# A change to a kernel

A Trainium2 kernel in Tile. Each change is traced through the code before it is run; then its result is given, and at the end why.

## The reference

~~~python
import jax, jax.numpy as jnp
from jax import lax
import numpy as np
D_MODEL = 2048
BATCH = 1
SEQ = 256
DEPTH = 2
N_MIXERS = 2
N_A_LAYERS = (DEPTH + 1) // 2
N_B_LAYERS = DEPTH // 2
BRANCH_WIDTH = D_MODEL
SGU_CHUNK = 128
SGU_GROUPS = 16
SGU_GROUP_WIDTH = BRANCH_WIDTH // SGU_GROUPS
MOBA_HEADS = 16
MOBA_HEAD_DIM = BRANCH_WIDTH // MOBA_HEADS
MOBA_BLOCK = 256
MOBA_TOP_K = 3
MOBA_Q_CHUNK = 16
PLE_DIM = 256
LN_EPS = 1e-5
DEEPNORM_ALPHA = (2 * DEPTH) ** 0.25
DEEPNORM_BETA = (8 * DEPTH) ** -0.25
kernel_name = "hybrid_sgu_moba_deepnorm_ple"
def layer_norm(x, g, b):
    xf = x.astype(jnp.float32)
    mu = jnp.mean(xf, axis=-1, keepdims=True)
    var = jnp.mean(jnp.square(xf - mu), axis=-1, keepdims=True)
    y = (xf - mu) * lax.rsqrt(var + LN_EPS)
    return (y * g.astype(jnp.float32) + b.astype(jnp.float32)).astype(x.dtype)
def sgu_mixer(x, w_in, v_g, v_b, w_s, b_s):
    B, S, _ = x.shape
    W = BRANCH_WIDTH
    h = x @ w_in
    uv = jax.nn.gelu(h[..., :2 * W])
    z = h[..., 2 * W:]
    u, v = uv[..., :W], uv[..., W:]
    v = layer_norm(v, v_g, v_b)
    nc = S // SGU_CHUNK
    v = v.reshape(B, nc, SGU_CHUNK, SGU_GROUPS, SGU_GROUP_WIDTH)
    causal = jnp.tril(jnp.ones((SGU_CHUNK, SGU_CHUNK), dtype=bool))
    w_causal = jnp.where(causal[None], w_s, jnp.zeros_like(w_s))
    s = jnp.einsum('gts,bnsgc->bntgc', w_causal, v) + b_s.T[None, None, :, :, None]
    s = s.reshape(B, S, W)
    return u * s * jax.nn.silu(z)
def moba_mixer(x, w_in):
    B, S, _ = x.shape
    H, hd, BLK, QC = MOBA_HEADS, MOBA_HEAD_DIM, MOBA_BLOCK, MOBA_Q_CHUNK
    h = x @ w_in
    q, k, v, z = jnp.split(h, 4, axis=-1)
    def heads(t):
        return t.reshape(B, S, H, hd).transpose(0, 2, 1, 3)
    q = heads(q) * (hd ** -0.5)
    k, v = heads(k), heads(v)
    nb = -(-S // BLK)
    pad = ((0, 0), (0, 0), (0, nb * BLK - S), (0, 0))
    k_blocks = jnp.pad(k, pad).reshape(B, H, nb, BLK, hd)
    v_blocks = jnp.pad(v, pad).reshape(B, H, nb, BLK, hd)
    k_mean = jnp.mean(k_blocks, axis=3)
    n_sel = min(MOBA_TOP_K, nb)
    blk_ids = jnp.arange(nb)
    b_ix = jnp.arange(B)[:, None, None, None]
    h_ix = jnp.arange(H)[None, :, None, None]
    neg_inf = jnp.float32(-jnp.inf)
    def chunk(c):
        q0 = c * QC
        qc = lax.dynamic_slice_in_dim(q, q0, QC, axis=2)
        own = q0 // BLK
        gate = jnp.einsum('bhqd,bhnd->bhqn', qc, k_mean).astype(jnp.float32)
        gate = jnp.where((blk_ids < own)[None, None, None, :], gate, neg_inf)
        _, idx = lax.top_k(gate, n_sel)
        slot_valid = jnp.repeat(jnp.arange(n_sel) < own, BLK)
        k_sel = k_blocks[b_ix, h_ix, idx].reshape(B, H, QC, n_sel * BLK, hd)
        v_sel = v_blocks[b_ix, h_ix, idx].reshape(B, H, QC, n_sel * BLK, hd)
        s_sel = jnp.einsum('bhqd,bhqkd->bhqk', qc, k_sel).astype(jnp.float32)
        s_sel = jnp.where(slot_valid[None, None, None, :], s_sel, neg_inf)
        k_own = lax.dynamic_slice_in_dim(k_blocks, own, 1, axis=2)[:, :, 0]
        v_own = lax.dynamic_slice_in_dim(v_blocks, own, 1, axis=2)[:, :, 0]
        s_own = jnp.einsum('bhqd,bhkd->bhqk', qc, k_own).astype(jnp.float32)
        q_pos = q0 + jnp.arange(QC)
        k_pos = own * BLK + jnp.arange(BLK)
        s_own = jnp.where((k_pos[None, :] <= q_pos[:, None])[None, None], s_own, neg_inf)
        probs = jax.nn.softmax(jnp.concatenate([s_sel, s_own], axis=-1), axis=-1).astype(v.dtype)
        o = jnp.einsum('bhqk,bhqkd->bhqd', probs[..., :n_sel * BLK], v_sel)
        o = o + jnp.einsum('bhqk,bhkd->bhqd', probs[..., n_sel * BLK:], v_own)
        return o
    out = lax.map(chunk, jnp.arange(S // QC))
    out = out.transpose(1, 0, 3, 2, 4).reshape(B, S, H * hd)
    return out * jax.nn.silu(z)
def setup_inputs(seed: int = 0) -> dict:
    key = jax.random.key(seed)
    ks = jax.random.split(key, 14)
    D, W = D_MODEL, BRANCH_WIDTH
    f32 = jnp.float32
    x = jax.random.normal(ks[0], (BATCH, SEQ, D), f32)
    p = jax.random.normal(ks[1], (DEPTH, BATCH, SEQ, PLE_DIM), f32)
    w_in_a = jax.random.normal(ks[2], (N_A_LAYERS, D, 3 * W), f32) * D ** -0.5
    sgu_norm_g = 1.0 + 0.05 * jax.random.normal(ks[3], (N_A_LAYERS, W), f32)
    sgu_norm_b = 0.05 * jax.random.normal(ks[4], (N_A_LAYERS, W), f32)
    w_s = jax.random.normal(ks[5], (N_A_LAYERS, SGU_GROUPS, SGU_CHUNK, SGU_CHUNK), f32) * SGU_CHUNK ** -0.5
    b_s = 1.0 + 0.1 * jax.random.normal(ks[6], (N_A_LAYERS, SGU_GROUPS, SGU_CHUNK), f32)
    w_in_b = jax.random.normal(ks[7], (N_B_LAYERS, D, 4 * W), f32) * D ** -0.5
    w_out = jax.random.normal(ks[8], (DEPTH, W, D), f32) * (W ** -0.5 * DEEPNORM_BETA)
    ln_g = 1.0 + 0.05 * jax.random.normal(ks[9], (DEPTH, D), f32)
    ln_b = 0.05 * jax.random.normal(ks[10], (DEPTH, D), f32)
    w_ple_gate = jax.random.normal(ks[11], (DEPTH, D, D), f32) * D ** -0.5
    w_ple_proj = jax.random.normal(ks[12], (DEPTH, PLE_DIM, D), f32) * PLE_DIM ** -0.5
    return {"x": x, "p": p, "w_in_a": w_in_a, "sgu_norm_g": sgu_norm_g,
            "sgu_norm_b": sgu_norm_b, "w_s": w_s, "b_s": b_s, "w_in_b": w_in_b,
            "w_out": w_out, "ln_g": ln_g, "ln_b": ln_b,
            "w_ple_gate": w_ple_gate, "w_ple_proj": w_ple_proj}
def reference(x, p, w_in_a, sgu_norm_g, sgu_norm_b, w_s, b_s, w_in_b,
              w_out, ln_g, ln_b, w_ple_gate, w_ple_proj):
    for i in range(DEPTH):
        j = i // N_MIXERS
        if i % N_MIXERS == 0:
            y = sgu_mixer(x, w_in_a[j], sgu_norm_g[j], sgu_norm_b[j], w_s[j], b_s[j])
        else:
            y = moba_mixer(x, w_in_b[j])
        y = y @ w_out[i]
        x = layer_norm(DEEPNORM_ALPHA * x + y, ln_g[i], ln_b[i])
        x = x + jax.nn.sigmoid(x @ w_ple_gate[i]) * (p[i] @ w_ple_proj[i])
    return x
_drawn_inputs = setup_inputs
def setup_inputs(seed=0):
    import zlib
    import numpy as np
    out = dict(_drawn_inputs(seed))
    spreads = {}
    factors = {'sgu_norm_g': 23.188, 'sgu_norm_b': 22.864, 'b_s': 5.06}
    for name, (base, spread) in spreads.items():
        noise = np.random.default_rng([zlib.crc32(name.encode()), seed]).standard_normal(out[name].shape)
        drawn = base * np.exp(spread * noise) if base else spread * noise
        out[name] = __import__('jax').numpy.asarray(drawn.astype(out[name].dtype))
    for name, factor in factors.items():
        out[name] = (out[name] * factor).astype(out[name].dtype)
    return out
~~~

## The kernel

This version passes the check below.

~~~python
from contextlib import ExitStack
import concourse.bass as bass
import concourse.tile as tile
from concourse import mybir
from concourse._compat import with_exitstack
from concourse.masks import make_identity
F32 = mybir.dt.float32
F32R = mybir.dt.float32r
AF = mybir.ActivationFunctionType
ALU = mybir.AluOpType
P = 128
D = 2048
S = 256
KT = D // P
NM = S // P
NS = D // 512
PLE = 256
DEPTH = 2
EPS = 1e-5
ALPHA = (2 * DEPTH) ** 0.25
HD = 128
QK_SCALE = HD ** -0.5
MASKED = -3.0e38
AHEAD = 2
WARM = 8
PP_AHEAD = (1, 2)
PP_BEFORE = 3
PP_MID = 5
PARTS = 2
NT4 = 21
NT2 = 18
def f32(ap):
    return ap.bitcast(F32)
@with_exitstack
def decoder_trunk(ctx: ExitStack, tc: tile.TileContext, xT, pT, wv_a, wu_a, wz_a, w_sT, b_s,
                  wv_b, wqkz_b, w_out, w_gate, w_proj, cols, out):
    nc = tc.nc
    consts = ctx.enter_context(tc.tile_pool(name="consts", bufs=1))
    wpool = ctx.enter_context(tc.tile_pool(name="wpool", bufs=3))
    act = ctx.enter_context(tc.tile_pool(name="act", bufs=1))
    small = ctx.enter_context(tc.tile_pool(name="small", bufs=4))
    psum = ctx.enter_context(tc.tile_pool(name="psum", bufs=8, space=bass.MemoryType.PSUM))
    def t2(name):
        return act.tile([P, 512], F32, name=name, tag="t2", bufs=NT2)
    def t4(name):
        return act.tile([P, 1024], F32R, name=name, tag="t4", bufs=NT4)
    def bank(name):
        return psum.tile([P, 512], F32, name=name, tag="bank", bufs=8)
    def in2(t):
        return t.rearrange("p (i s) -> p i s", i=2)
    def split(src, n="s", g=2):
        t = t4(n).rearrange("p (g h s) -> p g h s", g=g, h=2)
        src = src.rearrange("p (g s) -> p g s", g=g)
        nc.scalar.activation(t[:, :, 0, :], src, AF.Copy)
        nc.vector.tensor_sub(t[:, :, 1, :], src, f32(t[:, :, 0, :]))
        return t
    def of_two(t):
        return [t[:, i] for i in range(2)]
    chunks = [wv_a[k] for k in range(KT)] + [wu_a[f] for f in range(KT)] + [wz_a[f] for f in range(KT)]
    for i in range(DEPTH):
        if i == 1:
            chunks += [wv_b[h, c] for h in range(2) for c in range(KT // 2)]
            chunks += [wqkz_b[j * KT + h] for h in range(KT) for j in range(2)]
            chunks += [wqkz_b[2 * KT + f] for f in range(KT)]
        chunks += [w_out[i, f] for f in range(KT)]
        chunks += [w_proj[i, h] for h in range(2)]
        chunks += [w_gate[i, f] for f in range(KT)]
    ready = []
    taken = [0]
    def load_weights():
        src = chunks[len(ready)]
        hi = wpool.tile([P, D], F32R, name="wh", tag="wh")
        lo = wpool.tile([P, D], F32R, name="wl", tag="wl")
        parts = 4 if len(ready) < 3 else PARTS
        n = D // parts
        for i in range(parts):
            c = slice(i * n, (i + 1) * n)
            raw = wpool.tile([P, D // PARTS], F32, name="wr", tag="wr", bufs=4)[:, 0:n]
            nc.sync.dma_start(raw, src[:, c])
            nc.scalar.activation(hi[:, c], raw, AF.Copy)
            nc.vector.tensor_sub(lo[:, c], raw, f32(hi[:, c]))
        ready.append((hi, lo))
    def weights(ahead=AHEAD):
        while len(ready) < min(taken[0] + 1 + ahead, len(chunks)):
            load_weights()
        taken[0] += 1
        hl, ready[taken[0] - 1] = ready[taken[0] - 1], None
        return hl
    ident = consts.tile([P, P], F32, name="ident")
    make_identity(nc, ident)
    ones = consts.tile([P, P], F32R, name="ones")
    nc.gpsimd.memset(f32(ones), 1.0)
    avg = consts.tile([P, P], F32R, name="avg")
    nc.gpsimd.memset(f32(avg), 1.0 / D)
    half = consts.tile([P, NM], F32, name="half")
    nc.gpsimd.memset(half, -0.5)
    col = consts.tile([P, 6, KT], F32, name="col")
    nc.gpsimd.dma_start(col, cols)
    causal = consts.tile([P, 3, P], F32, name="causal")
    nc.gpsimd.memset(causal, 0.0)
    for b in (0, 2):
        nc.gpsimd.affine_select(out=causal[:, b, :], in_=causal[:, b, :], pattern=[[-1, P]],
                                compare_op=ALU.is_ge, fill=MASKED, base=0, channel_multiplier=1)
    later = []
    def at(units, f, *args):
        later.append([units, f, args])
    def tick():
        due = [t for t in later if t[0] <= 1]
        later[:] = [[n - 1, f, a] for n, f, a in later if n > 1]
        for _, f, a in due:
            f(*a)
    def column_units(n, xs, step=KT):
        ps = [bank("f") for _ in range(n)]
        ws_ = []
        for k0 in range(0, KT, step):
            for u in range(n):
                if k0 == 0:
                    ws_.append([t.rearrange("p (k c) -> p k c", k=KT) for t in weights()])
                wh, wl = ws_[u]
                for k in range(k0, k0 + step):
                    hh = (ps[u], wh[:, k, :], xs[k].rearrange("p h s -> p (h s)"))
                    lh = (ps[u][:, 0:S], wl[:, k, :], xs[k][:, 0, :])
                    for j, m in enumerate((hh, lh) if k < KT - 1 else (lh, hh)):
                        nc.tensor.matmul(*m, start=k == 0 and j == 0, stop=k == KT - 1 and j == 1,
                                         skip_group_check=True)
                if k0 + step == KT:
                    tick()
        return ps
    def halves_sum(o, ps):
        nc.scalar.activation(o, ps[:, 0:S], AF.Copy)
        nc.vector.tensor_add(o, o, ps[:, S:2 * S])
    def row_unit(banks, ks, xs, order=None):
        NN = len(banks[0])
        wh, wl = (t.rearrange("p (k n c) -> p k n c", k=len(ks), n=NN) for t in weights())
        def three(i, m, ns):
            k = ks[i]
            c = slice(m * P, (m + 1) * P)
            xh, xl = xs[k][:, 0, c], xs[k][:, 1, c]
            for n in ns:
                nc.tensor.matmul(banks[m][n], xh, wh[:, i, n, :], start=k == 0, stop=False)
                nc.tensor.matmul(banks[m][n], xh, wl[:, i, n, :], start=False, stop=False)
            for n in ns:
                nc.tensor.matmul(banks[m][n], xl, wh[:, i, n, :], start=False, stop=k == KT - 1)
        if order:
            for m, n in order:
                for i in range(len(ks)):
                    three(i, m, [n])
        else:
            for i in range(len(ks)):
                for m in range(NM):
                    three(i, m, range(NN))
        tick()
    warm = bank("warm")
    for _ in range(WARM):
        nc.tensor.matmul(warm[:, 0:P], ident, ident, start=True, stop=True)
    xs = [None] * KT
    def load_x(k):
        raw = t2("xr")
        nc.sync.dma_start(in2(raw), xT[:, k:k + 2, :])
        xs[k:k + 2] = of_two(split(raw, "x"))
    ws, bs, q4 = [None] * 4, [None] * 4, [None] * 4
    def load_mixing(j):
        raw = t2("wsr")
        c = slice(j * 512, (j + 1) * 512)
        nc.sync.dma_start(raw, w_sT[:, c])
        nc.gpsimd.affine_select(out=raw, in_=raw, pattern=[[0, 4], [1, P]], compare_op=ALU.is_ge,
                                fill=0.0, base=0, channel_multiplier=-1)
        ws[j] = split(raw, "ws", 4)
        bs[j] = t2("bs")
        nc.sync.dma_start(bs[j], b_s[c].partition_broadcast(P))
    def mixing_bias(j):
        rp = bank("rs")
        rp4 = rp.rearrange("p (g t) -> p g t", g=4)
        nc.tensor.matmul(rp4, ones, ws[j][:, :, 0, :], start=True, stop=False)
        nc.tensor.matmul(rp4, ones, ws[j][:, :, 1, :], start=False, stop=True)
        q4[j] = t2("q4")
        for i in range(4):
            c = slice(i * P, (i + 1) * P)
            nc.vector.scalar_tensor_tensor(q4[j][:, c], rp[:, c], col[:, 1, 4 * j + i:4 * j + i + 1],
                                           bs[j][:, c], op0=ALU.mult, op1=ALU.add)
    load_x(0)
    for j in range(4):
        at(5 + 2 * j, load_mixing, j)
    vb = [[bank("v") for _ in range(NS)] for _ in range(NM)]
    for k in range(KT):
        row_unit(vb, (k,), xs, [(m, n) for m in range(NM) for n in range(NS)] if k == KT - 1 else None)
        if k % 2 == 0 and k + 2 < KT:
            load_x(k + 2)
    v = [[None] * NS for _ in range(NM)]
    vst = small.tile([P, NM, NS, 6], F32, name="vst")
    vmv = small.tile([P, NM, 2], F32, name="vmv")
    vs = [[None] * NS for _ in range(NM)]
    for m in range(NM):
        for n in range(NS):
            v[m][n] = t2("v")
            nc.scalar.activation(v[m][n], vb[m][n], AF.Gelu_apprx_tanh)
            nc.vector.bn_stats(vst[:, m, n, :], v[m][n])
        nc.vector.bn_aggr(vmv[:, m, :], vst[:, m])
    vrs = small.tile([P, NM], F32, name="vrs")
    nc.vector.tensor_scalar(vrs, vmv[:, :, 1], EPS, None, op0=ALU.add)
    nc.gpsimd.tensor_tensor(vrs, vrs, half, op=ALU.pow)
    def norm_v(n):
        for m in range(NM):
            nc.vector.tensor_scalar(v[m][n], v[m][n], vmv[:, m, 0:1], vrs[:, m:m + 1],
                                    op0=ALU.subtract, op1=ALU.mult)
            vs[m][n] = split(v[m][n], "vn", 1)[:, 0]
    us = [None] * (KT // 2)
    def spatial(f):
        s = t2("s")
        for i in range(2):
            g = 2 * f + i
            sp = bank("sp").rearrange("p (m h t) -> p m h t", m=NM, h=2)
            w = ws[g // 4][:, g % 4]
            for m in range(NM):
                vh, vl = (vs[m][g // 4][:, j, (g % 4) * P:(g % 4 + 1) * P] for j in range(2))
                nc.tensor.matmul(sp[:, m], vh, w, start=True, stop=False, skip_group_check=True)
                nc.tensor.matmul(sp[:, m, 0, :], vl, w[:, 0, :], start=False, stop=True,
                                 skip_group_check=True)
            q = q4[g // 4][:, (g % 4) * P:(g % 4 + 1) * P]
            o = s[:, i * S:(i + 1) * S].rearrange("p (m t) -> p m t", m=NM)
            nc.vector.scalar_tensor_tensor(o, sp[:, :, 0, :], col[:, 0, g:g + 1],
                                           q[:, None, :].to_broadcast([P, NM, P]), op0=ALU.mult, op1=ALU.add)
            nc.vector.scalar_tensor_tensor(o, sp[:, :, 1, :], col[:, 0, g:g + 1], o,
                                           op0=ALU.mult, op1=ALU.add)
        nc.vector.tensor_mul(us[f], us[f], s)
    def feature_pairs(emit, xs, first=1):
        for j in range(KT // 2):
            t = t2("fp")
            ps = []
            if j == 0 and first > 1:
                ps = column_units(2, xs, first)
            for i in range(2):
                b = ps[i] if ps else column_units(1, xs)[0]
                halves_sum(t[:, i * S:(i + 1) * S], b)
            emit(j, t)
    for n in range(NS):
        at(2 * n + 1, norm_v, n)
        at(2 * n + 2, mixing_bias, n)
    for f in range(KT // 2):
        at(2 * f + 5, spatial, f)
    def gelu_u(j, t):
        nc.scalar.activation(t, t, AF.Gelu_apprx_tanh)
        us[j] = t
    feature_pairs(gelu_u, xs)
    def gated(o):
        br = []
        def emit(j, t):
            nc.scalar.activation(t, t, AF.Silu)
            nc.vector.tensor_mul(t, t, o[j])
            br.extend(of_two(split(t, "b")))
        feature_pairs(emit, xs)
        return br
    br = gated(us)
    def after(i, br, R):
        ps_ = t2("pr")
        nc.sync.dma_start(in2(ps_), pT[i])
        pk = of_two(split(ps_, "p"))
        acc = t2("acc")
        sd, sq = acc[:, 0:S], acc[:, S:2 * S]
        def rows(f):
            return R[f // 2][:, (f % 2) * S:(f % 2 + 1) * S]
        def residual(f, ps):
            r = rows(f)
            nc.vector.scalar_tensor_tensor(r, r, ALPHA, ps[:, 0:S], op0=ALU.mult, op1=ALU.add)
            nc.vector.tensor_add(r, r, ps[:, S:2 * S])
        def center(f, q):
            nc.vector.tensor_sub(rows(f), rows(f), shift)
            nc.scalar.activation(q, rows(f), AF.Square)
        def gather(f):
            q = t2("q")[:, 0:S]
            center(f, sq if f == 0 else q)
            if f == 0:
                nc.vector.tensor_copy(sd, rows(0))
            else:
                nc.vector.tensor_add(sd, sd, rows(f))
                nc.vector.tensor_add(sq, sq, q)
        acc0 = t2("acc0")
        c0 = acc0[:, 0:S]
        shift = acc0[:, S:2 * S]
        H = KT // 2
        for f in range(H):
            if f % 2 == 0:
                pair_ = column_units(2, br, 8) if f == 0 else None
            ps = pair_[f] if f < 2 else column_units(1, br)[0]
            residual(f, ps)
            if f == 1:
                nc.vector.tensor_add(c0, rows(0), rows(1))
            elif f:
                nc.vector.tensor_add(c0, c0, rows(f))
        ch = t4("ch")
        nc.scalar.activation(ch[:, 0:S], c0, AF.Copy)
        nc.vector.tensor_sub(ch[:, S:2 * S], c0, f32(ch[:, 0:S]))
        for f in range(H, KT):
            ps = column_units(1, br)[0]
            if f == H:
                cb = bank("cb")
                nc.tensor.matmul(cb[:, 0:S], avg, ch[:, 0:S], start=True, stop=False)
                nc.tensor.matmul(cb[:, 0:S], avg, ch[:, S:2 * S], start=False, stop=True)
                nc.scalar.activation(shift, cb[:, 0:S], AF.Copy, scale=2.0)
            residual(f, ps)
            if f < KT - 1:
                gather(f - H)
                if f == KT - 2:
                    gather(H - 1)
                gather(f)
        q = t2("q")[:, 0:S]
        center(KT - 1, q)
        ah = split(acc, "ah", 1)[:, 0]
        dh = t4("dh").rearrange("p (h d s) -> p h d s", h=2, d=2)
        for d, src in enumerate((rows(KT - 1), q)):
            nc.scalar.activation(dh[:, 0, d, :], src, AF.Copy)
            nc.vector.tensor_sub(dh[:, 1, d, :], src, f32(dh[:, 0, d, :]))
        pp = []
        wp = []
        def embed(j):
            if j % 4 == 0:
                wp[:] = [t.rearrange("p (k c) -> p k c", k=2) for t in weights(PP_AHEAD[j // 4])]
            wh, wl = wp
            ps = bank("pp")
            for u in range(2):
                o = ps[:, u * S:(u + 1) * S]
                c = slice(((2 * j + u) % 8) * P, ((2 * j + u) % 8 + 1) * P)
                for k in range(2):
                    nc.tensor.matmul(o, wh[:, k, c], pk[k][:, 0, :], start=k == 0, stop=False)
                    nc.tensor.matmul(o, wh[:, k, c], pk[k][:, 1, :], start=False, stop=False)
                    nc.tensor.matmul(o, wl[:, k, c], pk[k][:, 0, :], start=False, stop=k == 1)
            pp.append(t2("pp"))
            nc.scalar.activation(pp[j], ps, AF.Copy)
        st = bank("st")
        for j in range(PP_BEFORE):
            embed(j)
        nc.tensor.matmul(st, avg, ah[:, 0, :], start=True, stop=False)
        nc.tensor.matmul(st, avg, ah[:, 1, :], start=False, stop=False)
        for h in range(2):
            nc.tensor.matmul(st, avg, dh[:, h].rearrange("p d s -> p (d s)"), start=False, stop=h == 1)
        mr = t2("mr")
        mu, var = mr[:, 0:S], mr[:, S:2 * S]
        nc.scalar.activation(mu, st[:, 0:S], AF.Copy)
        nc.scalar.activation(var, mu, AF.Square)
        nc.vector.scalar_tensor_tensor(var, st[:, S:2 * S], EPS, var, op0=ALU.add, op1=ALU.subtract)
        rv = small.tile([P, NM], F32, name="rv")
        diag = t2("diag")[:, 0:S]
        for m in range(NM):
            c = slice(m * P, (m + 1) * P)
            nc.vector.scalar_tensor_tensor(diag[:, c], var[:, c], 1.0, ident, op0=ALU.mult, op1=ALU.mult,
                                           accum_out=rv[:, m:m + 1])
        nc.gpsimd.tensor_tensor(rv, rv, half, op=ALU.pow)
        for m in range(NM):
            nc.vector.tensor_scalar(diag[:, m * P:(m + 1) * P], ident, rv[:, m:m + 1], None, op0=ALU.mult)
        for j in range(PP_BEFORE, PP_MID):
            embed(j)
        rb = bank("rb")
        nc.tensor.matmul(rb[:, 0:S], f32(ones), diag, start=True, stop=True)
        rstd = rb[:, 0:S]
        gcol, bcol = 2 + 2 * i, 3 + 2 * i
        xn = []
        def norm_pair(j):
            r2 = in2(R[j])
            nc.vector.tensor_sub(r2, r2, mu[:, None, :].to_broadcast([P, 2, S]))
            nc.vector.tensor_mul(r2, r2, rstd[:, None, :].to_broadcast([P, 2, S]))
            for u in range(2):
                k = 2 * j + u
                nc.scalar.activation(r2[:, u, :], r2[:, u, :], AF.Identity, scale=col[:, gcol, k:k + 1],
                                     bias=col[:, bcol, k:k + 1])
            xn.extend(of_two(split(R[j], "xn")))
        for j in range(KT // 2):
            norm_pair(j)
            if PP_MID + j < KT // 2:
                embed(PP_MID + j)
        xo = []
        def emit(j, t):
            for c in ([slice(0, 512)] if i < DEPTH - 1 else [slice(0, S), slice(S, 2 * S)]):
                nc.scalar.activation(t[:, c], t[:, c], AF.Sigmoid)
                nc.vector.tensor_mul(t[:, c], t[:, c], pp[j][:, c])
                nc.vector.tensor_add(R[j][:, c], R[j][:, c], t[:, c])
            if i < DEPTH - 1:
                xo.extend(of_two(split(R[j], "x2")))
            else:
                for u in range(2):
                    nc.sync.dma_start(out[(2 * j + u) * P:(2 * j + u + 1) * P, :], R[j][:, u * S:(u + 1) * S])
        feature_pairs(emit, xn, 4)
        return xo
    x0 = [t2("x0") for _ in range(KT // 2)]
    for j in range(KT // 2):
        nc.sync.dma_start(in2(x0[j]), xT[:, 2 * j:2 * j + 2, :])
    xs = after(0, br, x0)
    vk = [[None] * NS for _ in range(NM)]
    order = [(m, n) for m in range(NM) for n in range(2)]
    for h in range(2):
        banks = [[bank("y") for _ in range(2)] for _ in range(NM)]
        for c in range(KT // 2):
            row_unit(banks, (2 * c, 2 * c + 1), xs, order if c == KT // 2 - 1 else None)
        for m, n in order:
            vk[m][2 * h + n] = split(banks[m][n], "vk", 1)[:, 0]
    oT = [None] * (KT // 2)
    blocks = (slice(0, P), slice(P, 3 * P))
    w3 = slice(0, 3 * P)
    def scores(h, qk):
        qh, ql = qk[:, 0, 0, :], qk[:, 0, 1, :]
        kh, kl = qk[:, 1, 0, :], qk[:, 1, 1, :]
        c0, c1 = slice(0, P), slice(P, S)
        sc = bank("sc")
        o = sc.rearrange("p (a b) -> p a b", b=P)[:, 0:4:3, :]
        nc.tensor.matmul(o, qh[:, c0], qk[:, 1, :, c0], start=True, stop=False, skip_group_check=True)
        nc.tensor.matmul(sc[:, c0], ql[:, c0], kh[:, c0], start=False, stop=True, skip_group_check=True)
        o = sc[:, blocks[1]]
        nc.tensor.matmul(o, qh[:, c1], kh, start=True, stop=False, skip_group_check=True)
        nc.tensor.matmul(o, qh[:, c1], kl, start=False, stop=False, skip_group_check=True)
        nc.tensor.matmul(o, ql[:, c1], kh, start=False, stop=True, skip_group_check=True)
        s = t2("sm")
        nc.vector.tensor_add(s[:, w3], sc[:, w3], causal.rearrange("p a b -> p (a b)"))
        nc.vector.tensor_add(s[:, c0], s[:, c0], sc[:, 3 * P:4 * P])
        mx = small.tile([P, NM], F32, name="mx")
        sm = small.tile([P, NM], F32, name="sum")
        for m in range(NM):
            nc.vector.tensor_reduce(mx[:, m:m + 1], s[:, blocks[m]], axis=mybir.AxisListType.X, op=ALU.max)
        nc.vector.tensor_scalar(mx, mx, -QK_SCALE, None, op0=ALU.mult)
        for m in range(NM):
            nc.scalar.activation(s[:, blocks[m]], s[:, blocks[m]], AF.Exp, scale=QK_SCALE,
                                 bias=mx[:, m:m + 1], accum_out=sm[:, m:m + 1])
        nc.vector.reciprocal(sm, sm)
        for m in range(NM):
            nc.vector.tensor_scalar(s[:, blocks[m]], s[:, blocks[m]], sm[:, m:m + 1], None, op0=ALU.mult)
        at(2, probs, h, s)
    def probs(h, s):
        tp = bank("pt")
        for b in range(3):
            nc.tensor.transpose(tp[:, b * P:(b + 1) * P], s[:, b * P:(b + 1) * P], ident)
        p = t4("pb").rearrange("p (h s) -> p h s", h=2)
        nc.scalar.activation(p[:, 0, w3], tp[:, w3], AF.Copy)
        nc.vector.tensor_sub(p[:, 1, w3], tp[:, w3], f32(p[:, 0, w3]))
        at(1, values, h, p)
    def values(h, p):
        ov = bank("ov")
        hc = slice((h % 4) * HD, (h % 4 + 1) * HD)
        c0, c1 = slice(0, S), slice(2 * P, 3 * P)
        vh, vl = (vk[0][h // 4][:, j, hc] for j in range(2))
        nc.tensor.matmul(ov[:, 0:S], vh, p[:, 0, c0], start=True, stop=False, skip_group_check=True)
        nc.tensor.matmul(ov[:, 0:S], vh, p[:, 1, c0], start=False, stop=False, skip_group_check=True)
        nc.tensor.matmul(ov[:, 0:S], vl, p[:, 0, c0], start=False, stop=True, skip_group_check=True)
        vh, vl = (vk[1][h // 4][:, j, hc] for j in range(2))
        nc.tensor.matmul(ov[:, S:2 * S].rearrange("p (h s) -> p h s", h=2), vh, p[:, :, c1],
                         start=True, stop=False, skip_group_check=True)
        nc.tensor.matmul(ov[:, S:S + P], vl, p[:, 0, c1], start=False, stop=True, skip_group_check=True)
        if h % 2 == 0:
            oT[h // 2] = t2("o")
        o = oT[h // 2][:, (h % 2) * S:(h % 2 + 1) * S]
        nc.scalar.activation(o, ov[:, 0:S], AF.Copy)
        for a in (2, 3):
            nc.vector.tensor_add(o[:, P:S], o[:, P:S], ov[:, a * P:(a + 1) * P])
    def head(h, t):
        at(1, scores, h, split(t, "qk"))
    for h in range(KT):
        t = t2("qk")
        for j in range(2):
            halves_sum(t[:, j * S:(j + 1) * S], column_units(1, xs)[0])
        head(h, t)
    br = gated(oT)
    after(1, br, x0)
def kernel(x, p, w_in_a, sgu_norm_g, sgu_norm_b, w_s, b_s, w_in_b, w_out, ln_g, ln_b,
           w_ple_gate, w_ple_proj):
    import numpy as np
    import concourse.bacc as bacc
    from concourse.bass_utils import run_bass_kernel_spmd
    def lay(a):
        return np.ascontiguousarray(np.asarray(a))
    def by_column(w):
        w = np.asarray(w)
        return lay(w.reshape(w.shape[0] // P, P, w.shape[1] // P, P).transpose(2, 1, 0, 3)).reshape(
            w.shape[1] // P, P, -1)
    def by_half(w):
        w = np.asarray(w)
        return lay(w.reshape(w.shape[0] // (2 * P), 2, P, 2, D // 2).transpose(3, 0, 2, 1, 4)).reshape(
            2, w.shape[0] // (2 * P), P, D)
    x, p, w_in_a, w_in_b = (np.asarray(a) for a in (x, p, w_in_a, w_in_b))
    wa, wb = w_in_a[0], w_in_b[0]
    def tiles_of(a):
        a = np.asarray(a)
        return a.reshape(-1, KT, P).transpose(2, 0, 1)
    ln_g, ln_b = np.asarray(ln_g), np.asarray(ln_b)
    vecs = np.stack([np.asarray(sgu_norm_g)[0], np.asarray(sgu_norm_b)[0], ln_g[0], ln_b[0], ln_g[1], ln_b[1]])
    arrays = {
        "xT": lay(x[0].T.reshape(KT, P, S).transpose(1, 0, 2)),
        "pT": lay(p[:, 0].transpose(0, 2, 1).reshape(DEPTH, PLE // P, P, S).transpose(0, 2, 1, 3)),
        "wv_a": lay(wa[:, D:2 * D].reshape(KT, P, D)),
        "wu_a": by_column(wa[:, :D]),
        "wz_a": by_column(wa[:, 2 * D:]),
        "w_sT": lay(np.asarray(w_s)[0].transpose(2, 0, 1).reshape(P, KT * P)),
        "b_s": lay(np.asarray(b_s)[0].reshape(-1)),
        "wv_b": by_half(wb[:, 2 * D:3 * D]),
        "wqkz_b": by_column(np.concatenate([wb[:, :2 * D], wb[:, 3 * D:]], axis=1)),
        "w_out": np.stack([by_column(w) for w in np.asarray(w_out)]),
        "w_gate": np.stack([by_column(w) for w in np.asarray(w_ple_gate)]),
        "w_proj": np.stack([by_half(w)[:, 0] for w in np.asarray(w_ple_proj)]),
        "cols": lay(tiles_of(vecs)),
    }
    nc = bacc.Bacc("TRN2", target_bir_lowering=False, num_devices=1)
    args = [nc.dram_tensor(f"in_{k}", a.shape, mybir.dt.from_np(a.dtype), kind="ExternalInput").ap()
            for k, a in arrays.items()]
    o = nc.dram_tensor("out", (D, S), F32, kind="ExternalOutput").ap()
    with tile.TileContext(nc) as tc:
        decoder_trunk(tc, *args, o)
    r = run_bass_kernel_spmd(nc, [{f"in_{k}": a for k, a in arrays.items()}], core_ids=[0])
    return lay(r.results[0]["out"].T).reshape(1, S, D)
~~~

## The check

Each version is built for the chip and then run in the instruction-level simulator with its race detector on. The run must end, and the outputs must be finite and agree with the reference within bounds. A version can fail by a data race, a semaphore race, a deadlock, NaN or inf, wrong values, a read of memory that it has not written, or a refusal by the build. The simulator fills memory that was never written with NaN and refuses most reads of bytes that still belong to an earlier tile. Tile gives a tile its slot at its first write; tiles of one tag take their slots in the order in which the code first writes them, while other ready work may be reordered; a deadlock over slots is found when the kernel is built.

## Change 1, to the kernel above

~~~diff
--- before.py
+++ after.py
@@ -24,8 +24,8 @@
 AHEAD = 2
 WARM = 8
 PP_AHEAD = (1, 2)
-PP_BEFORE = 3
-PP_MID = 5
+PP_MID = 2
+ON_POOL = (2, 4, 6)
 PARTS = 2
 NT4 = 21
 NT2 = 18
@@ -109,7 +109,7 @@
         later[:] = [[n - 1, f, a] for n, f, a in later if n > 1]
         for _, f, a in due:
             f(*a)
-    def column_units(n, xs, step=KT):
+    def column_units(n, xs, step=KT, joined=False):
         ps = [bank("f") for _ in range(n)]
         ws_ = []
         for k0 in range(0, KT, step):
@@ -118,11 +118,15 @@
                     ws_.append([t.rearrange("p (k c) -> p k c", k=KT) for t in weights()])
                 wh, wl = ws_[u]
                 for k in range(k0, k0 + step):
-                    hh = (ps[u], wh[:, k, :], xs[k].rearrange("p h s -> p (h s)"))
                     lh = (ps[u][:, 0:S], wl[:, k, :], xs[k][:, 0, :])
-                    for j, m in enumerate((hh, lh) if k < KT - 1 else (lh, hh)):
-                        nc.tensor.matmul(*m, start=k == 0 and j == 0, stop=k == KT - 1 and j == 1,
-                                         skip_group_check=True)
+                    if joined:
+                        ms = [(ps[u][:, 0:S], wh[:, k, :], xs[k][:, h, :]) for h in range(2)] + [lh]
+                    else:
+                        ms = [(ps[u], wh[:, k, :], xs[k].rearrange("p h s -> p (h s)"))]
+                        ms.insert(k < KT - 1, lh)
+                    for j, m in enumerate(ms):
+                        nc.tensor.matmul(*m, start=k == 0 and j == 0,
+                                         stop=k == KT - 1 and j == len(ms) - 1, skip_group_check=True)
                 if k0 + step == KT:
                     tick()
         return ps
@@ -223,8 +227,8 @@
             nc.vector.scalar_tensor_tensor(o, sp[:, :, 1, :], col[:, 0, g:g + 1], o,
                                            op0=ALU.mult, op1=ALU.add)
         nc.vector.tensor_mul(us[f], us[f], s)
-    def feature_pairs(emit, xs, first=1):
-        for j in range(KT // 2):
+    def feature_pairs(emit, xs, first=1, n=KT // 2):
+        for j in range(n):
             t = t2("fp")
             ps = []
             if j == 0 and first > 1:
@@ -259,30 +263,27 @@
         sd, sq = acc[:, 0:S], acc[:, S:2 * S]
         def rows(f):
             return R[f // 2][:, (f % 2) * S:(f % 2 + 1) * S]
-        def residual(f, ps):
-            r = rows(f)
-            nc.vector.scalar_tensor_tensor(r, r, ALPHA, ps[:, 0:S], op0=ALU.mult, op1=ALU.add)
-            nc.vector.tensor_add(r, r, ps[:, S:2 * S])
-        def center(f, q):
-            nc.vector.tensor_sub(rows(f), rows(f), shift)
-            nc.scalar.activation(q, rows(f), AF.Square)
-        def gather(f):
-            q = t2("q")[:, 0:S]
-            center(f, sq if f == 0 else q)
-            if f == 0:
-                nc.vector.tensor_copy(sd, rows(0))
-            else:
-                nc.vector.tensor_add(sd, sd, rows(f))
-                nc.vector.tensor_add(sq, sq, q)
         acc0 = t2("acc0")
         c0 = acc0[:, 0:S]
         shift = acc0[:, S:2 * S]
         H = KT // 2
+        def square(f, q):
+            nc.scalar.activation(q, rows(f), AF.Square)
+        def gather(f):
+            if f == 0:
+                square(f, sq)
+                nc.vector.tensor_copy(sd, rows(0))
+            else:
+                q = t2("q")[:, 0:S]
+                square(f, q)
+                nc.vector.tensor_add(sd, sd, rows(f))
+                nc.vector.tensor_add(sq, sq, q)
+        first = column_units(2, br, 8)
         for f in range(H):
-            if f % 2 == 0:
-                pair_ = column_units(2, br, 8) if f == 0 else None
-            ps = pair_[f] if f < 2 else column_units(1, br)[0]
-            residual(f, ps)
+            ps = first[f] if f < 2 else column_units(1, br)[0]
+            r = rows(f)
+            nc.vector.scalar_tensor_tensor(r, r, ALPHA, ps[:, 0:S], op0=ALU.mult, op1=ALU.add)
+            nc.vector.tensor_add(r, r, ps[:, S:2 * S])
             if f == 1:
                 nc.vector.tensor_add(c0, rows(0), rows(1))
             elif f:
@@ -291,25 +292,44 @@
         nc.scalar.activation(ch[:, 0:S], c0, AF.Copy)
         nc.vector.tensor_sub(ch[:, S:2 * S], c0, f32(ch[:, 0:S]))
         for f in range(H, KT):
-            ps = column_units(1, br)[0]
+            last = f == KT - 1
+            ps = column_units(1, br, joined=last)[0]
             if f == H:
                 cb = bank("cb")
                 nc.tensor.matmul(cb[:, 0:S], avg, ch[:, 0:S], start=True, stop=False)
                 nc.tensor.matmul(cb[:, 0:S], avg, ch[:, S:2 * S], start=False, stop=True)
                 nc.scalar.activation(shift, cb[:, 0:S], AF.Copy, scale=2.0)
-            residual(f, ps)
-            if f < KT - 1:
-                gather(f - H)
-                if f == KT - 2:
-                    gather(H - 1)
-                gather(f)
+            r = rows(f)
+            if f == H:
+                nc.vector.scalar_tensor_tensor(r, r, ALPHA, shift, op0=ALU.mult, op1=ALU.subtract)
+            nc.vector.tensor_add(r, r, ps[:, 0:S])
+            if not last:
+                nc.vector.tensor_add(r, r, ps[:, S:2 * S])
+                n = rows(f + 1)
+                nc.vector.scalar_tensor_tensor(n, n, ALPHA, shift, op0=ALU.mult, op1=ALU.subtract)
+                for o in ([f - H, f] if f < KT - 2 else [f - H, H - 1, f]):
+                    if o < H:
+                        nc.vector.tensor_sub(rows(o), rows(o), shift)
+                    gather(o)
         q = t2("q")[:, 0:S]
-        center(KT - 1, q)
-        ah = split(acc, "ah", 1)[:, 0]
-        dh = t4("dh").rearrange("p (h d s) -> p h d s", h=2, d=2)
-        for d, src in enumerate((rows(KT - 1), q)):
-            nc.scalar.activation(dh[:, 0, d, :], src, AF.Copy)
-            nc.vector.tensor_sub(dh[:, 1, d, :], src, f32(dh[:, 0, d, :]))
+        square(KT - 1, q)
+        st, rb = bank("st"), bank("rb")
+        for j, (d_, q_) in enumerate(((sd, sq), (rows(KT - 1), q))):
+            for u, src in enumerate((d_, q_)):
+                for m in range(NM):
+                    nc.tensor.matmul(st[:, 2 * m + u:2 * m + u + 1], src[:, m * P:(m + 1) * P], f32(avg[:, 0:1]),
+                                     start=j + u + m == 0, stop=j == 1, skip_group_check=True)
+            nc.tensor.matmul(rb[:, 0:S], f32(avg), d_, start=j == 0, stop=j == 1)
+        mu = t2("mu")[:, 0:S]
+        nc.scalar.activation(mu, rb[:, 0:S], AF.Copy)
+        st2 = st[:, 0:2 * NM].rearrange("p (m u) -> p m u", u=2)
+        rv = small.tile([P, NM], F32, name="rv")
+        nc.scalar.activation(rv, st2[:, :, 0], AF.Square)
+        nc.vector.scalar_tensor_tensor(rv, st2[:, :, 1], EPS, rv, op0=ALU.add, op1=ALU.subtract)
+        nc.gpsimd.tensor_tensor(rv, rv, half, op=ALU.pow)
+        diag = t2("diag")[:, 0:S]
+        for m in range(NM):
+            nc.vector.tensor_scalar(diag[:, m * P:(m + 1) * P], ident, rv[:, m:m + 1], None, op0=ALU.mult)
         pp = []
         wp = []
         def embed(j):
@@ -326,60 +346,51 @@
                     nc.tensor.matmul(o, wl[:, k, c], pk[k][:, 0, :], start=False, stop=k == 1)
             pp.append(t2("pp"))
             nc.scalar.activation(pp[j], ps, AF.Copy)
-        st = bank("st")
-        for j in range(PP_BEFORE):
+        for j in range(PP_MID):
             embed(j)
-        nc.tensor.matmul(st, avg, ah[:, 0, :], start=True, stop=False)
-        nc.tensor.matmul(st, avg, ah[:, 1, :], start=False, stop=False)
-        for h in range(2):
-            nc.tensor.matmul(st, avg, dh[:, h].rearrange("p d s -> p (d s)"), start=False, stop=h == 1)
-        mr = t2("mr")
-        mu, var = mr[:, 0:S], mr[:, S:2 * S]
-        nc.scalar.activation(mu, st[:, 0:S], AF.Copy)
-        nc.scalar.activation(var, mu, AF.Square)
-        nc.vector.scalar_tensor_tensor(var, st[:, S:2 * S], EPS, var, op0=ALU.add, op1=ALU.subtract)
-        rv = small.tile([P, NM], F32, name="rv")
-        diag = t2("diag")[:, 0:S]
-        for m in range(NM):
-            c = slice(m * P, (m + 1) * P)
-            nc.vector.scalar_tensor_tensor(diag[:, c], var[:, c], 1.0, ident, op0=ALU.mult, op1=ALU.mult,
-                                           accum_out=rv[:, m:m + 1])
-        nc.gpsimd.tensor_tensor(rv, rv, half, op=ALU.pow)
-        for m in range(NM):
-            nc.vector.tensor_scalar(diag[:, m * P:(m + 1) * P], ident, rv[:, m:m + 1], None, op0=ALU.mult)
-        for j in range(PP_BEFORE, PP_MID):
-            embed(j)
-        rb = bank("rb")
-        nc.tensor.matmul(rb[:, 0:S], f32(ones), diag, start=True, stop=True)
-        rstd = rb[:, 0:S]
-        gcol, bcol = 2 + 2 * i, 3 + 2 * i
+        nc.tensor.matmul(rb[:, S:2 * S], f32(ones), diag, start=True, stop=True, skip_group_check=True)
+        rstd = rb[:, S:2 * S]
+        gcol, bcol = col[:, 2 + 2 * i], col[:, 3 + 2 * i]
         xn = []
         def norm_pair(j):
             r2 = in2(R[j])
-            nc.vector.tensor_sub(r2, r2, mu[:, None, :].to_broadcast([P, 2, S]))
-            nc.vector.tensor_mul(r2, r2, rstd[:, None, :].to_broadcast([P, 2, S]))
+            (nc.gpsimd if j in ON_POOL else nc.vector).tensor_sub(r2, r2, mu[:, None, :].to_broadcast([P, 2, S]))
+            t = t4("xn").rearrange("p (g h s) -> p g h s", g=2, h=2)
             for u in range(2):
                 k = 2 * j + u
-                nc.scalar.activation(r2[:, u, :], r2[:, u, :], AF.Identity, scale=col[:, gcol, k:k + 1],
-                                     bias=col[:, bcol, k:k + 1])
-            xn.extend(of_two(split(R[j], "xn")))
+                g, b = gcol[:, k:k + 1], bcol[:, k:k + 1]
+                nc.vector.scalar_tensor_tensor(r2[:, u, :], r2[:, u, :], g, rstd, op0=ALU.mult, op1=ALU.mult)
+                nc.scalar.activation(t[:, u, 0, :], r2[:, u, :], AF.Identity, bias=b)
+                nc.vector.scalar_tensor_tensor(t[:, u, 1, :], r2[:, u, :], b, f32(t[:, u, 0, :]),
+                                               op0=ALU.add, op1=ALU.subtract)
+            xn.extend(of_two(t))
         for j in range(KT // 2):
             norm_pair(j)
             if PP_MID + j < KT // 2:
                 embed(PP_MID + j)
         xo = []
         def emit(j, t):
-            for c in ([slice(0, 512)] if i < DEPTH - 1 else [slice(0, S), slice(S, 2 * S)]):
-                nc.scalar.activation(t[:, c], t[:, c], AF.Sigmoid)
-                nc.vector.tensor_mul(t[:, c], t[:, c], pp[j][:, c])
-                nc.vector.tensor_add(R[j][:, c], R[j][:, c], t[:, c])
+            nc.scalar.activation(t, t, AF.Sigmoid)
+            nc.vector.tensor_mul(t, t, pp[j])
+            for u in range(2):
+                finish(2 * j + u, t[:, u * S:(u + 1) * S])
             if i < DEPTH - 1:
                 xo.extend(of_two(split(R[j], "x2")))
-            else:
-                for u in range(2):
-                    nc.sync.dma_start(out[(2 * j + u) * P:(2 * j + u + 1) * P, :], R[j][:, u * S:(u + 1) * S])
-        feature_pairs(emit, xn, 4)
-        return xo
+        def finish(f, t):
+            r = rows(f)
+            nc.vector.scalar_tensor_tensor(r, r, bcol[:, f:f + 1], t, op0=ALU.add, op1=ALU.add)
+            if i == DEPTH - 1:
+                nc.sync.dma_start(out[f * P:(f + 1) * P, :], r)
+        if i < DEPTH - 1:
+            feature_pairs(emit, xn, 4)
+            return xo
+        feature_pairs(emit, xn, 4, KT // 2 - 1)
+        for f in (KT - 2, KT - 1):
+            ps = column_units(1, xn, joined=True)[0][:, 0:S]
+            t = t2("sg")[:, 0:S]
+            nc.scalar.activation(t, ps, AF.Sigmoid)
+            nc.vector.tensor_mul(t, t, pp[f // 2][:, (f % 2) * S:(f % 2 + 1) * S])
+            finish(f, t)
     x0 = [t2("x0") for _ in range(KT // 2)]
     for j in range(KT // 2):
         nc.sync.dma_start(in2(x0[j]), xT[:, 2 * j:2 * j + 2, :])
@@ -434,20 +445,16 @@
         ov = bank("ov")
         hc = slice((h % 4) * HD, (h % 4 + 1) * HD)
         c0, c1 = slice(0, S), slice(2 * P, 3 * P)
-        vh, vl = (vk[0][h // 4][:, j, hc] for j in range(2))
-        nc.tensor.matmul(ov[:, 0:S], vh, p[:, 0, c0], start=True, stop=False, skip_group_check=True)
-        nc.tensor.matmul(ov[:, 0:S], vh, p[:, 1, c0], start=False, stop=False, skip_group_check=True)
-        nc.tensor.matmul(ov[:, 0:S], vl, p[:, 0, c0], start=False, stop=True, skip_group_check=True)
-        vh, vl = (vk[1][h // 4][:, j, hc] for j in range(2))
-        nc.tensor.matmul(ov[:, S:2 * S].rearrange("p (h s) -> p h s", h=2), vh, p[:, :, c1],
-                         start=True, stop=False, skip_group_check=True)
-        nc.tensor.matmul(ov[:, S:S + P], vl, p[:, 0, c1], start=False, stop=True, skip_group_check=True)
+        steps = ((0, c0, 0, p[:, 0, c0]), (0, c0, 0, p[:, 1, c0]), (0, c0, 1, p[:, 0, c0]),
+                 (1, slice(P, 3 * P), 0, p[:, :, c1]), (1, slice(P, S), 1, p[:, 0, c1]))
+        for j, (m, n, a, b) in enumerate(steps):
+            nc.tensor.matmul(ov[:, n], vk[m][h // 4][:, a, hc], b, start=j == 0, stop=j == 4,
+                             skip_group_check=True)
         if h % 2 == 0:
             oT[h // 2] = t2("o")
         o = oT[h // 2][:, (h % 2) * S:(h % 2 + 1) * S]
         nc.scalar.activation(o, ov[:, 0:S], AF.Copy)
-        for a in (2, 3):
-            nc.vector.tensor_add(o[:, P:S], o[:, P:S], ov[:, a * P:(a + 1) * P])
+        nc.vector.tensor_add(o[:, P:S], o[:, P:S], ov[:, S:3 * P])
     def head(h, t):
         at(1, scores, h, split(t, "qk"))
     for h in range(KT):
~~~

### Trace

1. Hunks in order.
- Constants: `PP_BEFORE` goes, `PP_MID = 2`, `ON_POOL = (2, 4, 6)`.
- `column_units`: `joined` puts three matmuls per k into `ps[:, 0:S]`.
- `feature_pairs`: trip count `n`.
- `after`, residual: `shift` is subtracted early; `square` and `gather` are rewritten.
- `after`, statistics: N=1 matmuls into `st[:, 0:4]`, mean into `rb[:, 0:S]`, new `mu`, `rv`, `diag`; `ah`, `dh`, `mr` go.
- `rstd` moves to `rb[:, S:2*S]`; `norm_pair` uses GpSimd for j = 2, 4, 6; the bias moves to `finish`; the last two units of layer 1 are joined.
- `values`: five matmuls in bank `ov` under one `start`.

2. `column_units`, plain path. `ms.insert(k < KT - 1, lh)` gives index 1 for k = 0..14, so (hh, lh), and index 0 for k = 15, so (lh, hh). The `start` falls on hh over all 512 columns, as before. Joined path: wh·xh, wh·xl, wl·xh, all into columns 0:256, `start` at k = 0, j = 0 only. Is the unwritten half read? At f = 15 `if not last` guards `ps[:, S:2 * S]`, and the tail takes `[0][:, 0:S]`. Neither reads it.

3. Is `shift` subtracted once per row?
- Rows 0..7: `r*ALPHA + ps0 + ps1`, summed into `c0` unshifted. `ch` is taken from `c0` before any shift.
- f = 8: `shift` is written by the activation, then `r*ALPHA - shift`, both halves added, row 9 prepared; the list is [0, 8].
- f = 11: row 12 prepared, list [3, 11].
- f = 14: row 15 prepared, list [6, 7, 14].
- f = 15: one add, then `square(KT - 1, q)`.
Rows 0..7 lose `shift` under `o < H`, rows 9..15 in the prepare line, row 8 under `f == H`. Rows 0..14 are gathered once each, and `gather(0)` is first, so `sq` and `sd` are written before the adds.

4. Bank `st`. Column is `2*m + u`. For j = 0 the order is columns 0, 2, 1, 3, with `start` only at j+u+m = 0. The Trainium skill, "PSUM — Partial Sum Buffer", states that a first matmul clears the written-bits of the whole bank in the quadrants it writes, and that a later matmul overwrites where the bit is clear and adds where it is set. The output spans 128 partitions, so columns 2, 1, 3 overwrite at j = 0 and all four add at j = 1. The `rb` start between them hits another bank. Shapes: lhsT [128 features, 128 tokens], rhs [128, 1], out [128, 1]. Both operands are fp32; TensorE reads SBUF and writes fp32 to PSUM. `avg` holds 1/2048, so u = 0 is the mean and u = 1 the mean square per token. `rv = (st2[:,:,1] + EPS) - mean²`, one PSUM input per instruction, and `pow` with `half` gives rstd with token m*128+p on partition p. `diag` block m is `ident * rv[:, m]`, and ones·diag puts rstd of token t in column t on every partition.

5. Bank `rb`. Columns 0:256 get `avg`ᵀ·sd with `start`, then `avg`ᵀ·row 15. `mu` is copied to SBUF. The later `start=True` matmul on 256:512 clears bits and no data, and nothing accumulates on 0:256 again. Could the ScalarE read of `rb[:, 0:S]` collide with that write? Both are accesses of the one tile `rb` inside a TileContext, where same-bank pairs of two engines are serialized. After that only VectorE reads `rstd`.

6. `norm_pair`. GpSimd touches `r2` and `mu`, both t2 tiles in SBUF, so its lack of a PSUM port does not bite. `(r - mu) * g * rstd` is stored in R without bias; `t[:, u, 0, :]` is R + b rounded to F32R, `t[:, u, 1, :]` is (R + b) − hi. `gcol[:, k:k + 1]` is a [128, 1] slice of `col[:, 2 + 2*i]`. `finish` computes (R + b) + t once per f: f = 0..15 through `emit` in layer 0, and 0..13 plus the tail 14, 15 in layer 1. The output DMA follows each `finish` on the same `r`. `finish` is defined before `emit` is first called. GpSimd neighbours: `pow` on `rv`, then subtractions on other tiles, with no Pool-to-Pool data read.

7. `values`. Step 0 starts and writes 0:256; steps 1, 2 add. Step 3 writes `ov[:, 128:384]` from `p[:, :, c1]`, 2×128 columns: the hi half adds on 128:256 (bits set), the lo half overwrites 256:384 (bits cleared at step 0). Step 4 adds vl·p_hi on 128:256. The reads are 0:256 and `ov[:, S:3 * P]` = 256:384, all written. Is a flat 256-column output against a [128, 2, 128] moving operand accepted? The counts match at 256; the reverse form, `sp[:, m]` with matching 3-D shapes, does not settle it, and the Trainium skill does not say. The builder's shape check is not printed.

8. t2 slots, 18. At the statistics: R 8, `acc`, `acc0`, `q`, `mu`, `diag` = 13. `acc` and `q` free after the `st` matmuls, `acc0` after its last subtraction. In the norm phase: R 8, `pp` up to 8, `mu` until `norm_pair(7)`, `diag` until the `rb` matmul. `diag` frees when only `pp[0..1]` exist. Peak is 8 + 8 + 1 = 17, and one `fp` makes 18. In layer 1 `oT` was consumed by `gated`. The tail `sg` tiles come after `pp[0..6]` are freed.

9. PSUM banks, 8. Live: `st` briefly, `rb` until `norm_pair(7)`, `pp` banks freed by ScalarE copies, two `f` banks. Embeds 0, 1 precede the `rb` matmul on TensorE and wait only on weights, `pk` and free slots, so at most five or so banks are needed.

10. Weight slots, 3 per tag. Let G be the last `w_out` chunk. `embed(0)` takes G+1 with ahead 1, loading G+2. `embed(4)` now sits after `norm_pair(2)`, takes G+2 with ahead 2, and loads G+3 and G+4. G+4 needs the slot of G+1, last read by `embed(3)`, already issued. The first gate pair takes G+3 and loads G+5 into the slot of G+2 (free after `embed(7)`), then takes G+4 and loads G+6, which waits on G+3. That wait existed with the same counts, and G+3's matmuls need only `xn`, written earlier in the code. No cycle appears. t4: `pk`, 8 `xn`, 8 `x2` = 17 of 21, with `ah` and `dh` gone.

11. Weighing. No race, stale read or slot cycle was found, and the arithmetic matches the reference. The riskiest new accesses are the shared-bank accumulations in `st` and `ov`, closed by `start=j + u + m == 0` and `start=j == 0` clearing the bank once before any other write. The open risk is a build refusal on the step 3 shapes in `values` or on the one-column fp32 matmuls, which the printed lines do not show. The forecast is a pass.

Verdict before the run: it passes the check (chance of passing: 72 in 100).

### Result

The version passed the check.

## Why change 1 passed

A near version gave wrong values:

~~~text
output 0 (1, 256, 2048): relative error 2.151e+00 (under 2e-2 is asked for); farthest at (0, 103, 444): 18.425731658935547 for 2.6793148517608643
~~~

From that version to this one:

~~~diff
--- before.py
+++ after.py
@@ -319,5 +319,5 @@
                 for m in range(NM):
                     nc.tensor.matmul(st[:, 2 * m + u:2 * m + u + 1], src[:, m * P:(m + 1) * P], f32(avg[:, 0:1]),
-                                     start=j == 0, stop=j == 1, skip_group_check=True)
+                                     start=j + u + m == 0, stop=j == 1, skip_group_check=True)
             nc.tensor.matmul(rb[:, 0:S], f32(avg), d_, start=j == 0, stop=j == 1)
         mu = t2("mu")[:, 0:S]
@@ -446,18 +446,14 @@
         hc = slice((h % 4) * HD, (h % 4 + 1) * HD)
         c0, c1 = slice(0, S), slice(2 * P, 3 * P)
-        vh, vl = (vk[0][h // 4][:, j, hc] for j in range(2))
-        nc.tensor.matmul(ov[:, 0:S], vh, p[:, 0, c0], start=True, stop=False, skip_group_check=True)
-        nc.tensor.matmul(ov[:, 0:S], vh, p[:, 1, c0], start=False, stop=False, skip_group_check=True)
-        nc.tensor.matmul(ov[:, 0:S], vl, p[:, 0, c0], start=False, stop=True, skip_group_check=True)
-        vh, vl = (vk[1][h // 4][:, j, hc] for j in range(2))
-        nc.tensor.matmul(ov[:, S:2 * S].rearrange("p (h s) -> p h s", h=2), vh, p[:, :, c1],
-                         start=True, stop=False, skip_group_check=True)
-        nc.tensor.matmul(ov[:, S:S + P], vl, p[:, 0, c1], start=False, stop=True, skip_group_check=True)
+        steps = ((0, c0, 0, p[:, 0, c0]), (0, c0, 0, p[:, 1, c0]), (0, c0, 1, p[:, 0, c0]),
+                 (1, slice(P, 3 * P), 0, p[:, :, c1]), (1, slice(P, S), 1, p[:, 0, c1]))
+        for j, (m, n, a, b) in enumerate(steps):
+            nc.tensor.matmul(ov[:, n], vk[m][h // 4][:, a, hc], b, start=j == 0, stop=j == 4,
+                             skip_group_check=True)
         if h % 2 == 0:
             oT[h // 2] = t2("o")
         o = oT[h // 2][:, (h % 2) * S:(h % 2 + 1) * S]
         nc.scalar.activation(o, ov[:, 0:S], AF.Copy)
-        for a in (2, 3):
-            nc.vector.tensor_add(o[:, P:S], o[:, P:S], ov[:, a * P:(a + 1) * P])
+        nc.vector.tensor_add(o[:, P:S], o[:, P:S], ov[:, S:3 * P])
     def head(h, t):
         at(1, scores, h, split(t, "qk"))
~~~

The weakest place is bank `st`, where four one-column sums share one bank over all 128 partitions. The rule comes from the Trainium skill, "PSUM — Partial Sum Buffer": a first matmul clears the written-bits of the whole bank in the quadrants it writes, and a later matmul adds where the bit is set and overwrites where it is clear.

The column is `2 * m + u`, so j = 0 writes columns 0, 2, 1, 3. With `start=j + u + m == 0` only column 0 clears. Columns 2, 1, 3 overwrite and set their bits, and all four add at j = 1.

The near version has `start=j == 0`, so each of the four j = 0 matmuls clears the bank and only column 3 keeps its bit. At j = 1 columns 0, 2, 1 are overwritten with the term of `rows(KT - 1)` alone, and the 15 gathered rows are lost. For m = 0 the mean square keeps the term of one row tile out of 16, so `rv` and `rstd` come out several times too large. The message does not name the bank, but the `values` lines of the near version are those of the kernel above, which passes, so only the `start` on `st` is left as the fault. The farthest point fits it: token 103 lies in block m = 0, and 18.43 stands for 2.68, about 6.9 times. The run on a chip is not run.

The trace in hindsight. Step 4 decided it: it ordered the columns 0, 2, 1, 3 and found the single start on `st`. Step 10 is false in "takes G+1 with ahead 1, loading G+2": taking G with `AHEAD = 2` had already loaded G+1 and G+2, so `embed(0)` loads nothing. The slot reasoning after it still holds. With `PP_MID = 5` the earlier kernel issued `embed(4)` before `norm_pair(0)` and `embed(7)` after `norm_pair(2)`; now `embed(4)` follows `norm_pair(2)` and `embed(7)` follows `norm_pair(5)`, while the order of the `weights` calls and their ahead values are unchanged. Step 7 rested on a builder shape check that is not printed and said so. The pass settles that the build accepts the flat `ov[:, n]` output against `p[:, :, c1]` and the one-column fp32 matmuls, and that the t2, PSUM and weight slots form no cycle.

To carry over. When several accumulation groups are packed into disjoint columns of one PSUM bank on the same partitions and are interleaved, list the matmuls in issue order and check that only the first one issued carries `start`, since each further `start` clears the written-bits of the groups still open.
